# A change to a kernel

A Trainium2 kernel in Tile. Each change is traced through the code before it is run; then its result is given, and at the end why.

## The inputs

From the reference program:

~~~python
D_MODEL = 1024
BATCH = 1
SEQ = 2048
DEPTH = 1
PLE_DIM = 256
MIX_WIDTH = D_MODEL
GDN_WIDTH = MIX_WIDTH // 2
HGRN_WIDTH = MIX_WIDTH - GDN_WIDTH
HEAD_DIM = 128
GDN_HEADS = GDN_WIDTH // HEAD_DIM
HGRN_HEADS = HGRN_WIDTH // HEAD_DIM
CONV_WIDTH = 4
GDN_CHUNK = 64
HGRN_CHUNK = 16
D_FF = 4 * D_MODEL
EPS = 1e-6
OFF_GDN_QKV = 0
OFF_GDN_Z = OFF_GDN_QKV + 3 * GDN_WIDTH
OFF_GDN_A = OFF_GDN_Z + GDN_WIDTH
OFF_GDN_B = OFF_GDN_A + GDN_HEADS
OFF_HG_F = OFF_GDN_B + GDN_HEADS
OFF_HG_I = OFF_HG_F + HGRN_WIDTH
OFF_HG_Q = OFF_HG_I + HGRN_WIDTH
OFF_HG_G = OFF_HG_Q + HGRN_WIDTH
IN_COLS = OFF_HG_G + HGRN_WIDTH
kernel_name = 'hymba_gdn_hgrn2_sandwich_ple'
_drawn_inputs = setup_inputs
def setup_inputs(seed: int = 0) -> dict:
    key = jax.random.key(seed)
    ks = jax.random.split(key, 20)
    f32 = jnp.float32
    nrm = lambda k, shape, scale: scale * jax.random.normal(k, shape, f32)
    gain = lambda k, shape: 1.0 + 0.02 * jax.random.normal(k, shape, f32)
    return {
        'x': jax.random.normal(ks[0], (BATCH, SEQ, D_MODEL), f32),
        'p': jax.random.normal(ks[1], (DEPTH, BATCH, SEQ, PLE_DIM), f32),
        'pre_mix_norm': gain(ks[2], (DEPTH, D_MODEL)),
        'w_in': nrm(ks[3], (DEPTH, D_MODEL, IN_COLS), D_MODEL ** -0.5),
        'gdn_conv': nrm(ks[4], (DEPTH, CONV_WIDTH, 3 * GDN_WIDTH), CONV_WIDTH ** -0.5),
        'gdn_a_log': jnp.log(jax.random.uniform(ks[5], (DEPTH, GDN_HEADS), f32, 1.0, 16.0)),
        'gdn_dt_bias': nrm(ks[6], (DEPTH, GDN_HEADS), 0.1),
        'gdn_norm': gain(ks[7], (DEPTH, HEAD_DIM)),
        'hgrn_lb_logits': nrm(ks[8], (DEPTH, HGRN_WIDTH), 1.0),
        'hgrn_norm': gain(ks[9], (DEPTH, HEAD_DIM)),
        'w_out': nrm(ks[10], (DEPTH, MIX_WIDTH, D_MODEL), MIX_WIDTH ** -0.5),
        'post_mix_norm': gain(ks[11], (DEPTH, D_MODEL)),
        'pre_mlp_norm': gain(ks[12], (DEPTH, D_MODEL)),
        'w_mlp_up': nrm(ks[13], (DEPTH, D_MODEL, D_FF), D_MODEL ** -0.5),
        'w_mlp_down': nrm(ks[14], (DEPTH, D_FF, D_MODEL), D_FF ** -0.5),
        'post_mlp_norm': gain(ks[15], (DEPTH, D_MODEL)),
        'w_ple_proj': nrm(ks[16], (DEPTH, PLE_DIM, D_MODEL), PLE_DIM ** -0.5),
        'ple_norm': gain(ks[17], (DEPTH, D_MODEL)),
        'w_ple_gate': nrm(ks[18], (DEPTH, D_MODEL, D_MODEL), D_MODEL ** -0.5),
    }
def setup_inputs(seed=0):
    import zlib
    import numpy as np
    out = dict(_drawn_inputs(seed))
    spreads = {}
    factors = {'gdn_a_log': 4.188,
     'gdn_dt_bias': 8.0,
     'gdn_norm': 21.2,
     'hgrn_norm': 15.867,
     'post_mix_norm': 10.544,
     'pre_mlp_norm': 14.339,
     'post_mlp_norm': 18.501,
     'ple_norm': 36.394}
    for name, (base, spread) in spreads.items():
        noise = np.random.default_rng([zlib.crc32(name.encode()), seed]).standard_normal(out[name].shape)
        drawn = base * np.exp(spread * noise) if base else spread * noise
        out[name] = __import__('jax').numpy.asarray(drawn.astype(out[name].dtype))
    for name, factor in factors.items():
        out[name] = (out[name] * factor).astype(out[name].dtype)
    return out
~~~

## The kernel

This version passes the check below. Parts that the changes do not touch are left out, as marked.

~~~python
from contextlib import ExitStack
from functools import partial
import numpy as np
import concourse.bass as bass
import concourse.tile as tile
from concourse import mybir
from concourse._compat import with_exitstack
F32 = mybir.dt.float32
F32R = mybir.dt.float32r
BF16 = mybir.dt.bfloat16
U32 = mybir.dt.uint32
AF = mybir.ActivationFunctionType
ALU = mybir.AluOpType
AX = mybir.AxisListType
PSUM = bass.MemoryType.PSUM
DRAM = bass.MemoryType.DRAM
P = 128
T = 2048
D = 1024
KD = D // P
QT = 512
NQ = T // QT
NC = QT // P
# ... lines 24 to 33 left out
N_ROWS = R_CONV + 48
C_IDENT, C_NEG, C_UNIT, C_MASK = 0, 1, 3, 4
N_CONST = C_MASK + len(LEVELS)
OUT_STEPS = (1, 5) + tuple(range(7, 15)) + (15, 25)
MLP_STEPS = (1, 5) + tuple(range(7, 25, 2))
A_STEPS = ((3, 6, 7, 8, 9, 10, 12, 14) + tuple(range(16, 24)) + (24, 26, 28, 30, 32, 34, 36)
           + tuple(o for c in range(38, 50, 3) for o in (c, c + 1.5, c + 2))
# ... lines 41 to 47 stand in the diff
LAST = 44
def constants():
    j = np.arange(P)[:, None]
    i = np.arange(P)[None, :]
    c = np.zeros((P, N_CONST, P), np.float32)
    c[:, C_IDENT] = (i == j)
    c[:, C_NEG] = np.where(j <= i, 0.0, -1e30)
    c[:, C_NEG + 1] = np.where((NB - 1 - j // SB) * SB + j % SB <= i, 0.0, -1e30)
# ... lines 56 to 64 left out
def trunk(ctx, tc, x, xT, pT, vecs, w_in, w_ab, gdn_a_log, gdn_dt_bias, w_out, w_up, w_down,
          w_ple, w_gate, consts, out):
    nc = tc.nc
    V, S, G, PE = nc.vector, nc.scalar, nc.gpsimd, nc.tensor
    c0 = ctx.enter_context(tc.tile_pool(name="c0", bufs=1))
    ra = ctx.enter_context(tc.tile_pool(name="ra", bufs=10))
    wctx = ctx.enter_context(ExitStack())
    wp = wctx.enter_context(tc.tile_pool(name="wp", bufs=3, side="right"))
    st = ctx.enter_context(tc.tile_pool(name="st", bufs=2))
    cp = ctx.enter_context(tc.tile_pool(name="cp", bufs=1))
    ones = cp.tile([P, P], F32R, name="ones")
    sm = ctx.enter_context(tc.tile_pool(name="sm", bufs=3))
    sm.tile([P, 16], F32, tag="pad", name="pad", bufs=1)
    dr = ctx.enter_context(tc.tile_pool(name="dr", bufs=1, space=DRAM))
    pm = ctx.enter_context(tc.tile_pool(name="pm", bufs=2, space=PSUM))
    pp = ctx.enter_context(tc.tile_pool(name="pp", bufs=4, space=PSUM))
    ph = pp
    po = ctx.enter_context(tc.tile_pool(name="po", bufs=2, space=PSUM))
    def bank(name, pool=None):
        return (pool or pm).tile([P, QT], F32, tag="ps", name=name)
    def blk(c):
        return slice(c * P, (c + 1) * P)
    mixers = ctx.enter_context(ExitStack())
    cm = mixers.enter_context(tc.tile_pool(name="cm", bufs=1))
    cst = cm.tile([P, N_CONST, P], F32, name="cst")
    rows = cp.tile([N_ROWS, P], F32, name="rows")
    dec = c0.tile([4, 2], F32, name="dec")
    ident = cst[:, C_IDENT, :]
    negm = cst[:, C_NEG : C_NEG + 2, :]
    unit = cst[:, C_UNIT, :].rearrange("p (g i) -> p g i", i=SB)
    mask = [cst[:, C_MASK + n, : P if n else P // 2] for n in range(len(LEVELS))]
# ... lines 96 to 106 left out
    def vectors():
        ps = bank("ps_rows")
        PE.transpose(ps[:, :N_ROWS], rows, ident[:N_ROWS, :N_ROWS])
        V.tensor_copy(cols, ps[:, :N_ROWS])
        V.tensor_scalar(ple_w, cols[:, R_PLE : R_PLE + KD], 0.5, None, ALU.mult)
        V.tensor_tensor(lb, lg, lg, ALU.subtract)
        S.activation(lb, lb, AF.Exp)
        V.reciprocal(lb1, lb)
        V.tensor_tensor(lb, lb, lb1, ALU.mult)
        V.tensor_tensor(lb, lb, lb, ALU.subtract)
        V.tensor_scalar(ha, lb, -0.5, 0.5, ALU.mult, ALU.add)
        V.tensor_scalar(hna, ha, -1.0, None, ALU.mult)
        V.tensor_tensor(hb, lb, ha, ALU.add)
        S.activation(nexpa, dec[:, 0:1], AF.Exp)
        V.tensor_scalar(nexpa, nexpa, -1.0, None, ALU.mult)
    mhalf = c0.tile([P, NC], F32, name="mhalf")
    V.memset(mhalf, -0.5)
    one = cm.tile([P, P], F32, name="one")
    V.memset(one, 1.0)
    V.tensor_copy(ones, one)
    def rsqrt(v):
        G.tensor_tensor(v, v, mhalf, ALU.pow)
    def split(t, eng, raw):
        S.activation(t[:, 0], raw, AF.Copy)
# ... lines 131 to 133 left out
        raw = wp.tile([P, k, P], F32, tag="raw", name=f"raw_{name}", bufs=2)
# ... lines 135 to 146 left out
    def gemm(ps, terms):
        n = len(terms)
        for i, (a, b) in enumerate(terms):
            PE.matmul(ps, a, b, start=i == 0, stop=i == n - 1)
    def project(ps, w, xt):
        terms = []
        for k, xk in enumerate(xt):
            terms += [(w[:, 0, k, :], xk[:, 0, :]), (w[:, 0, k, :], xk[:, 1, :]), (w[:, 1, k, :], xk[:, 0, :])]
        gemm(ps, terms)
    def operand(pool, src, name, scale=None, rsb=None, raw=None, stage=None):
        if raw is None:
            raw = stage.tile([P, QT], F32, tag="ld", name=f"raw_{name}", bufs=2)
            nc.sync.dma_start(raw, src)
        if scale is not None:
            V.scalar_tensor_tensor(raw, raw, scale, rsb, ALU.mult, ALU.mult)
        t = pool.tile([P, 2, QT], F32R, tag="ring", name=name)
# ... lines 163 to 166 left out
    def split_in_place(t):
        S.activation(t[:, 0], plain(t), AF.Copy)
# ... lines 169 to 178 left out
    def spread(m, name):
        rd = dr.tile([1, QT], F32, name=f"rd_{name}")
        nc.sync.dma_start(rd.rearrange("o (p n) -> (o p) n", n=NC), m)
        return rd
    def spread_load(rd, name, pool=None, tag="rsb", bufs=2):
        rsb = (pool or st).tile([P, QT], F32, tag=tag, name=f"rsb_{name}", bufs=bufs)
        nc.sync.dma_start(rsb, rd.broadcast_to([P, QT]))
        return rsb
    def row_norm(acc, scale, eps, name):
        out = []
        for _ in norm_steps(acc, scale, eps, name, out.append):
            pass
        return out[0]
    def tok(q):
        return slice(q * QT, (q + 1) * QT)
# ... lines 194 to 198 left out
    def norm_steps(acc, scale, eps, name, done, pool=None):
# ... lines 200 to 202 left out
        ps = bank(f"nrm_{name}", pool or pp)
        PE.matmul(ps, ones, hl[:, 0, :], start=True, stop=False)
        PE.matmul(ps, ones, hl[:, 1, :], start=False, stop=True)
        row = acc[0:1, :]
        S.activation(row, ps[0:1, :], AF.Copy)
# ... lines 208 to 213 left out
        V.tensor_scalar(m, m, scale, eps, ALU.mult, ALU.add)
# ... lines 215 to 219 left out
    def stage_ple(i, name):
        raw = wp.tile([P, KD, P], F32, tag="raw", name=f"raw_{name}", bufs=2)
        nc.sync.dma_start(raw.rearrange("p (d k) n -> p d k n", k=2),
                          w_ple[4 * i : 4 * i + 4].rearrange("d p k n -> p d k n"))
        def ready(eng):
            w = wp.tile([P, 2, KD, P], F32R, tag="whl", name=f"w_{name}")
            for half in range(2):
                sl = slice(half * KD // 2, (half + 1) * KD // 2)
                split(w[:, :, sl], eng, raw[:, sl])
            return w
        return ready
    def embed(q, d, w, pt, pool=None):
        ps = bank(f"mme_{q}_{d}", pool)
        project(ps, w[:, :, 2 * (d % 4) : 2 * (d % 4) + 2], pt)
        return ps
    def evacuate(q, d, ps, accs, pool, bufs, sq=None):
        e = pool.tile([P, QT], F32, tag="ld", name=f"e{q}_{d}", bufs=bufs)
        S.activation(e, ps, AF.Copy)
        accs[q] = squares(accs[q], ps, d, f"e{q}", scratch=sq)
        return lambda: nc.sync.dma_start(ed[q][d], e)
    def embed_tile(q, d, w, pt, accs, pool, bufs):
        return evacuate(q, d, embed(q, d, w, pt), accs, pool, bufs)
    ctx.enter_context(tc.manual_schedule(engines={mybir.EngineType.PE}))
    x_r, xts, accs = {}, {0: []}, {0: None, 1: None}
# ... lines 244 to 248 left out
    def mix_operands(q):
        xin[q] = []
        for k in range(KD):
            t = next_pool().tile([P, 2, QT], F32R, tag="ring", name=f"mixT{q}_{k}")
            nc.sync.dma_start(plain(t), mixd[q][k])
            split_in_place(t)
            xin[q].append(t)
# ... lines 256 to 260 left out
            raw = wp.tile([P, KD, P], F32, tag="raw", name=f"raw_out{j}", bufs=2)
            nc.sync.dma_start(raw, w_out[order[j][1]])
            staged_out[j] = raw
    def ready_out(j):
# ... lines 265 to 271 left out
        raw = staged_out.pop(j)
        if q < RAW:
            split(w, V, raw)
        else:
            nc.sync.dma_start(w[:, 1].bitcast(F32), rests[d])
            S.activation(w[:, 0], raw, AF.Copy)
# ... lines 278 to 282 left out
    clock, agenda = [0], {}
    def tick():
        for gen in agenda.pop(clock[0], ()):
            next(gen, None)
        clock[0] += 1
    def half():
        for gen in agenda.pop(clock[0] - 0.5, ()):
            next(gen, None)
    def stage(name, src, k=KD):
        raw = wp.tile([P, k, P], F32, tag="raw", name=f"raw_{name}", bufs=2)
        nc.sync.dma_start(raw, src)
        def ready():
            w = wp.tile([P, 2, k, P], F32R, tag="whl", name=f"w_{name}")
            split(w, V, raw)
            return w
        return ready
    staged, split_w = {}, {}
    with ExitStack() as ectx:
        es = ectx.enter_context(tc.tile_pool(name="es", bufs=1))
        ET = mybir.EngineType
        with tc.manual_schedule(engines={ET.SP, ET.Activation, ET.DVE}):
# ... lines 304 to 330 stand in the diff
            def make(i):
                q, d = todo[i]
# ... lines 333 to 339 stand in the diff
            def scale(k):
                V.scalar_tensor_tensor(xraw[:, k], xraw[:, k], col(R_PREMIX + k), rsb, ALU.mult, ALU.mult)
            def ready_x0(k):
                t = ra.tile([P, 2, QT], F32R, tag="ring", name=f"xt0_{k}")
# ... lines 344 to 402 stand in the diff
        mp = mctx.enter_context(tc.tile_pool(name="mp", bufs=1))
        m2 = mctx.enter_context(tc.tile_pool(name="m2", bufs=2))
        def flat(t):
            return t.rearrange("p a b -> p (a b)")
        def mt(name, tag, bufs=1, shape=(P, NC, P)):
            return mp.tile(list(shape), F32, tag=tag, name=name, bufs=bufs)
        hist = mp.tile([P, 12, 3], F32, name="hist")
# ... lines 410 to 421 left out
        def x_scale(q):
            ss2 = sm.tile([P, 2, NC], F32, tag="ss2", name=f"ss2_x{q}")
            rows4 = x[tok(q), :].rearrange("(p c) d -> p c d", c=NC)
            halves, loaded = [(c, a) for c in range(NC) for a in range(2)], []
            for i in range(len(halves) + 1):
                if i < len(halves):
                    c, a = halves[i]
                    t = m2.tile([P, QT], F32, tag="ld", name=f"xs{q}_{c}_{a}", bufs=2)
                    nc.sync.dma_start(t, rows4[:, c, a * QT : (a + 1) * QT])
                    loaded.append(t)
                if i:
                    c, a = halves[i - 1]
                    t = loaded.pop(0)
                    S.activation(t, t, AF.Square, accum_out=ss2[:, a, c : c + 1])
                yield
            ss = c0.tile([P, NC], F32, tag="ss", name=f"ss_x{q}", bufs=2)
            V.tensor_tensor(ss, ss2[:, 0, :], ss2[:, 1, :], ALU.add)
            V.tensor_scalar(ss, ss, 1.0 / D, EPS, ALU.mult, ALU.add)
            rsqrt(ss)
            yield
            x_r[q] = spread(ss, f"x{q}")
        def decays(ps, q):
            gb = mt(f"gb_{q}", "gb", 1, (36, QT))
            sp = m2.tile([4, QT], F32, tag="tmp", name=f"sp_{q}")
            se = m2.tile([4, QT], F32, tag="th", name=f"se_{q}")
            S.activation(sp, ps[0:4, :], AF.Identity, bias=dec[:, 1:2])
            V.memset(gb, 0.0)
            S.activation(gb[32:36, :], ps[32:36, :], AF.Tanh, scale=0.5)
            V.tensor_scalar(gb[32:36, :], gb[32:36, :], 0.5, 0.5, ALU.mult, ALU.add)
            V.scalar_tensor_tensor(se, sp, -1.0, sp, ALU.mult, ALU.max)
            S.activation(se, se, AF.Exp, scale=-1.0)
# ... lines 453 to 460 stand in the diff
            nc.sync.dma_start(gd, gb[0:4, :])
            yield
            back = mt(f"gbb_{q}", "gbb", 1, (36, QT // 2))
            V.tensor_copy(back.rearrange("p (n b i) -> p n b i", b=NB, i=SB), odd_back(gb))
            ps = bank(f"ps_gb_{q}", ph)
            for c in range(NC):
                PE.transpose(ps[:, c * 36 : (c + 1) * 36], back[:, blk(c // 2)] if c % 2 else gb[:, blk(c)],
                             ident[:36, :36])
            gcol = sm.tile([P, NC, 36], F32, tag="gcol", name=f"gcol_{q}", bufs=2)
            V.tensor_copy(gcol.rearrange("p c n -> p (c n)"), ps[:, : NC * 36])
            V.tensor_scalar(gcol[:, :, 4:8], gcol[:, :, 0:4], -1.0, None, ALU.mult)
            decay[q][1] = gcol
# ... lines 473 to 479 left out
        def conv_silu(ps, j, name, tag, bufs, back):
            acc = m2.tile([P, QT], F32, tag="tmp", name=f"acc_{name}")
            S.activation(acc, ps, AF.Copy, scale=col(R_CONV + 36 + j))
            S.activation(hist[:, j, :], ps[:, QT - 3 :], AF.Copy)
# ... lines 484 to 494 left out
            call(clock[0] + 1, last)
# ... lines 496 to 504 left out
        def turned(src, name, pool=None):
            ps = bank(f"t_{name}", pool)
            for c in range(NC):
                PE.transpose(ps[:, blk(c)], src[:, blk(c)], ident)
# ... lines 509 to 513 left out
        def finish(q, h, pso, zt, extra, eps, n):
            og = st.tile([P, QT], F32, tag="late", name=f"og_{n}")
            sq = st.tile([P, QT], F32, tag="acc", name=f"osq_{n}", bufs=3)
            S.activation(sq, pso, AF.Square, scale=P ** -0.5)
# ... lines 518 to 521 left out
            yield from norm_steps(sq, 1.0, eps, n, rd.append)
            yield
            rsb = spread_load(rd[0], n)
            yield
            V.scalar_tensor_tensor(og, og, col(R_GNORM if h < 4 else R_HNORM), rsb, ALU.mult, ALU.mult)
# ... lines 527 to 529 left out
        def rows_of(g):
            return slice(g * SB, (g + 1) * SB)
        def gdn_mixer(q, h, live):
            n = f"g{q}_{h}"
            gf = mt(f"gf_{n}", "gf")
            nc.sync.dma_start(flat(gf), decay[q][0][h : h + 1, :].broadcast_to([P, QT]))
            yield
# ... lines 537 to 542 stand in the diff
            S.activation(cd, glast, AF.Exp)
            V.tensor_tensor(tail, glast, gc, ALU.subtract)
            S.activation(tail, tail, AF.Exp)
            e = mt(f"e_{n}", "e")
            V.tensor_tensor(by_pair(e), by_pair(gf), negm[:, None].broadcast_to([P, NC // 2, 2, P]), ALU.add)
# ... lines 548 to 553 stand in the diff
            rk = sm.tile([P, NC], F32, tag="rk", name=f"rk_{n}")
            cc = sm.tile([P, NC], F32, tag="cc", name=f"cc_{n}")
            ncc = sm.tile([P, NC], F32, tag="ncc", name=f"ncc_{n}")
            inv = sm.tile([P, NC], F32, tag="inv", name=f"inv_{n}")
            psk = turned(kT, f"k{n}", pp)
            ktail = mt(f"kt_{n}", "ktail", 2)
            for c in range(NC):
                junk = m2.tile([P, P], BF16, tag="jk", name=f"jk_{n}_{c}")
                S.activation(junk, psk[:, blk(c)], AF.Square, accum_out=ssk[:, c : c + 1])
            for c in range(NC):
                S.activation(ktail[:, c, :], psk[:, blk(c)], AF.Copy, scale=tail[:, c : c + 1])
# ... lines 565 to 569 left out
            V.tensor_tensor(cc, rk, rk, ALU.mult)
            V.tensor_tensor(cc, cc, beta, ALU.mult)
            V.tensor_scalar(ncc, cc, -1.0, None, ALU.mult)
            V.tensor_tensor(inv, ssk, rk, ALU.mult)
            yield
            qT = live.pop("q")
            q2 = m2.tile([P, QT], F32, tag="q2", name=f"q2_{n}")
            S.activation(q2, qT, AF.Square, scale=(EPS * P) ** 0.5)
            u = mt(f"u_{n}", "u")
            qk = mt(f"qk_{n}", "qk", 2)
            for c in range(0, NC, 2):
                ps = bank(f"kk_{n}_{c}", pp).rearrange("p (a b i) -> p a b i", a=2, b=2)
                for a in range(2):
                    sl = blk(c + a)
                    PE.matmul(ps[:, a, 0, :], kT[:, sl], kT[:, sl], start=True, stop=True)
                    PE.matmul(ps[:, a, 1, :], kT[:, sl], qT[:, sl], start=True, stop=True)
# ... lines 586 to 591 left out
            V.tensor_tensor(even(kT), even(kT), even(flat(gf)), ALU.mult)
            V.tensor_tensor(odd(kT), odd(kT), odd_back(flat(gf)), ALU.mult)
            V.tensor_tensor(qT, qT, flat(gf), ALU.mult)
            kg, qg = kT, qT
            yield
            psv = turned(live.pop("v"), f"v{n}", pp)
            vt = mt(f"vt_{n}", "vt", 2)
            S.activation(flat(vt), psv, AF.Copy)
# ... lines 600 to 605 left out
            for g in range(NB):
                S.activation(um[5][rows_of(g), :, rows_of(g ^ 1)], up[rows_of(g), :, g % 2, rows_of(g ^ 1)], AF.Copy)
            for a in range(2):
                S.activation(um[6][halves[a], :, halves[1 - a]], up[halves[a], :, a, halves[1 - a]], AF.Copy)
            sys = mt(f"sys_{n}", "sys", 1, (P, SB, SB))
            nc.sync.dma_start(
                flat(sys), ud.rearrange("c b j i -> (c b) (j i)")[:, None, :].broadcast_to([NC * NB, GR, SB * SB]))
# ... lines 613 to 628 left out
                    yield
            xd = dr.tile([NC, NB, SB, SB], F32, name=f"xd_{n}")
            nc.sync.dma_start(xd.rearrange("c b (g j) i -> (c b g) (j i)", g=GR), flat(xs))
            yield
            xt = mt(f"xt_{n}", "xt", 1, (P, NC, P // 2))
            xn = mt(f"xn_{n}", "xn", 1, (P, NC, P // 2))
            G.memset(xt, 0.0)
# ... lines 636 to 642 stand in the diff
                    PE.matmul(out[:, p], lhsT[:, p], rhs[:, p], start=True, stop=True)
            def two(t):
                return t.rearrange("p (n two) i -> p n (two i)", two=2)
            def pair_bank(name):
                return bank(f"{name}_{n}", pp)[:, : QT // 2].rearrange("p (a i) -> p a i", a=2)
            psp = pair_bank("psp5")
            pairs(psp, um[5], two(xn))
            for g in range(NB):
                S.activation(part[5][rows_of(g), :, rows_of(g ^ 1)], psp[rows_of(g), :, rows_of(0 if g % 2 else 3)],
                             AF.Copy)
            yield
            psx, pst = pair_bank("psx5"), pair_bank("pst5")
            pairs(psx, two(xt), part[5])
            pairs(pst, part[5], two(xt))
            for g, to in ((1, 0), (2, 1)):
                V.tensor_copy(by_pair(xn)[rows_of(g), :, g // 2, rows_of(to)], psx[rows_of(g), :, rows_of(3 * to)])
            for g in range(NB):
                at_b = rows_of(1 + g % 2)
                S.activation(two(xt)[rows_of(g), :, at_b], pst[rows_of(g), :, at_b], AF.Copy)
            yield
            psp = pair_bank("psp6")
            pairs(psp, um[6], two(xn))
            for a in range(2):
                S.activation(part[6][halves[1 - a], :, halves[a]], psp[halves[1 - a], :, halves[a]], AF.Copy)
            yield
            psd = pair_bank("psd6")
            pairs(psd, part[6], two(xt))
            xf = by_pair(xt_full)
            for a in range(2):
                S.activation(xt_full[halves[a], :, halves[a]], xt[halves[a]], AF.Copy)
            for a in range(2):
                S.activation(xf[halves[a], :, a, halves[1 - a]], psd[halves[a], :, halves[a]], AF.Copy)
            yield
            pso = bank(f"pso_{n}", po)
            for c in range(NC):
                s = state[h]
                psa = bank(f"psa_{n}_{c}", pp)[:, :P]
                PE.matmul(psa, kg[:, blk(c)], s, start=True, stop=True)
                r = m2.tile([P, P], F32, tag="r", name=f"r_{n}_{c}", bufs=1)
                V.scalar_tensor_tensor(r, vt[:, c, :], inv[:, c : c + 1], psa, ALU.mult, ALU.subtract)
                yield
# ... lines 684 to 690 stand in the diff
                s2 = mp.tile([P, P], F32, tag=f"S{h}", name=f"S_{n}_{c}", bufs=2)
                V.scalar_tensor_tensor(s2, s, cd[:, c : c + 1], pss, ALU.mult, ALU.add)
                PE.matmul(pso[:, blk(c)], s, qg[:, blk(c)], start=True, stop=False)
                PE.matmul(pso[:, blk(c)], w, qk[:, c, :], start=False, stop=True)
                state[h] = s2
                yield
            yield from finish(q, h, pso, live.pop("z"), q2, EPS * EPS * P, n)
# ... lines 698 to 704 left out
        def fold(dst, src, func, scale=1.0):
            for odd in range(2):
                t = src.rearrange("p (n two t) -> p n two t", two=2, t=P)[:, :, odd]
                S.activation(dst[:, odd * QT // 2 : (odd + 1) * QT // 2].rearrange("p (n t) -> p n t", t=P),
                             t[:, :, ::-1] if odd else t, func, scale=scale)
        def hgrn_mixer(q, h, live):
            n = f"h{q}_{h}"
            f, qk, v, zt = (live.pop(x) for x in ("f", "qk", "v", "z"))
            qq, k = qk[:, 0], qk[:, 1]
            att = mt(f"att_{n}", "att")
            columns_of = flat(att)
# ... lines 716 to 721 left out
            S.activation(by_half(both[:, 0], 1), side(qq, QT, 1, True), AF.Copy)
# ... lines 723 to 728 left out
            S.activation(by_half(both[:, 1], 2), side(qq, QT, 2, True), AF.Copy)
            yield
            for lev, s in enumerate(LEVELS):
# ... lines 732 to 735 left out
                if lev == 1:
                    ps0 = bank(f"at_{n}_d", ph)[:, : QT // 2]
                    PE.matmul(ps0, one, own, start=True, stop=True)
                    ps1 = bank(f"at_{n}_{lev}", ph).rearrange("p (c n) -> p c n", c=NC)
                    for c in range(NC):
                        PE.matmul(ps1[:, c, :], k[:, blk(c)], both[:, :, c * P // 2 : (c + 1) * P // 2],
                                  start=True, stop=True)
                    chunks = ps1.rearrange("p (a b) n -> p a b n", a=2)
                    eye = bass.AP(ident.tensor, ident.offset, [list(ident.ap[0]), [1, 2], [0, 2], [2, P // 2], [1, 1]])
# ... lines 745 to 749 left out
                else:
                    ps = bank(f"at_{n}_{lev}", ph)[:, : QT // 2].rearrange("p (a b n) -> p a b n", a=2, b=2)
                    for c in range(2):
                        queries = bass.AP(qq.tensor, qq.offset + c * P + s,
                                          [list(qq.ap[0]), [QT // 2 - s, 2], [2 * s, P // (2 * s)], [1, s]])
                        PE.matmul(ps[:, :, c, :], keys[:, blk(c)], queries, start=True, stop=True)
                late, early = (side(g, nb, 1, x).broadcast_to([P, 2, m, s]) for x in (True, False))
                V.tensor_tensor(side(k, QT, s, False), side(k, QT, s, False), late, ALU.mult)
                if 2 * s < P:
                    keys = m2.tile([P, QT // 2], F32, tag="keys", name=f"keys_{n}_{lev}")
                    S.activation(keys.rearrange("p (n a s) -> p a n s", a=2, s=2 * s), side(k, QT, 2 * s, False), AF.Copy)
# ... lines 761 to 771 left out
            S.activation(flat(kt), turned(k, f"hk{n}", ph), AF.Copy)
            yield
            pso = bank(f"pso_{n}", po)
            for c in range(NC):
# ... lines 776 to 778 left out
                pss = bank(f"pss_{n}_{c}", ph)
                PE.matmul(pss[:, :P], kt[:, at_c, :], v[:, at_c, :], start=True, stop=True)
                s2 = mp.tile([P, P], F32, tag=f"S{4 + h}", name=f"S_{n}_{c}", bufs=2)
                V.scalar_tensor_tensor(s2, s, g[:, at_c : at_c + 1], pss[:, :P], ALU.mult, ALU.add)
                PE.matmul(pso[:, blk(c)], s, qq[:, blk(at_c)][:, way], start=True, stop=False)
                PE.matmul(pso[:, blk(c)], v[:, at_c, :], att[:, at_c, way], start=False, stop=True)
# ... lines 785 to 795 left out
        def to_f(ps, q, h, g, b):
# ... lines 797 to 801 left out
            S.activation(f, th, AF.Identity, scale=ha[:, h : h + 1], bias=hb[:, h : h + 1])
            S.activation(qk[:, 1], th, AF.Identity, scale=hna[:, h : h + 1], bias=ha[:, h : h + 1])
            b["f"], b["qk"] = f, qk
        def to_i(ps, q, h, g, b):
            iT = m2.tile([P, QT], F32, tag="tmp", name=f"iT_h{q}_{h}")
            fold(iT, ps, AF.Copy)
            b["i"] = iT
        def turn_i(q, h, b):
            n = f"h{q}_{h}"
            v = m2.tile([P, NC, P], F32, tag="v", name=f"v_{n}", bufs=2)
            S.activation(flat(v), turned(b.pop("i"), f"i{n}", ph), AF.Copy)
            b["v"] = v
            yield
        def to_hq(ps, q, h, g, b):
            fold(b["qk"][:, 0], ps, AF.Silu)
        def to_hg(ps, q, h, g, b):
# ... lines 818 to 823 stand in the diff
                agenda.setdefault(t + o, []).append(gen)
        def call(t, fn):
            def once():
                fn()
                yield
            at(t, once(), (0,))
        STEPS = SPT = 3
        for q in range(NQ):
            works.append((f"ab{q}", "ab", w_ab, q, None, None, None, None))
            for h in range(4):
                g, b = {}, {}
                t = SPT * len(works)
                for j, then in KINDS:
                    works.append((f"{j}_{q}_{h}", f"in{j + h}", w_in[j + h], q, h, then, g, b))
                a_steps, b_steps = (A_LAST, B_LAST) if (q, h) == (NQ - 1, 3) else (A_STEPS, B_STEPS)
                if h:
                    a_steps = A_AHEAD + a_steps[2:]
                at(t, gdn_mixer(q, h, g), a_steps)
                at(t, turn_i(q, h, b), I_STEPS)
                at(t, hgrn_mixer(q, h, b), b_steps)
        last = t + LAST
        def stage_work(j):
            if j < len(works) and works[j][3] == 0:
                staged[j] = stage(works[j][0], works[j][2])
        def split_work(j):
            if j < len(works):
                split_w[j] = staged.pop(j)() if j in staged else reload(works[j][1], works[j][0])
        def keep_work(j):
            if works[j][3] == 0:
                keep(works[j][1], split_w[j])
        def load_x(q):
            rsb = spread_load(x_r[q], f"x{q}", m2, "rsx", 1)
            raws = {}
            def load(k):
                raws[k] = m2.tile([P, QT], F32, tag="ld", name=f"raw_xt{q}_{k}", bufs=2)
                nc.sync.dma_start(raws[k], xT[blk(k), tok(q)])
            def scale(k):
                V.scalar_tensor_tensor(raws[k], raws[k], col(R_PREMIX + k), rsb, ALU.mult, ALU.mult)
            def ready(k):
                t = ra.tile([P, 2, QT], F32R, tag="ring", name=f"xt{q}_{k}")
                split(t, V, raws.pop(k))
                xts[q].append(t)
# ... lines 866 to 869 left out
            for k in (2, 4):
                t = wp.tile([P, 2, QT], F32, tag="raw", name=f"raw_xt{q}_{k}", bufs=2)
                nc.sync.dma_start(t, xT[k * P : (k + 2) * P, tok(q)].rearrange("(k p) t -> p k t", p=P))
                raws[k], raws[k + 1] = t[:, 0], t[:, 1]
            for k in (0, 1):
                scale(k)
# ... lines 876 to 878 left out
            for k in range(2, KD):
                scale(k)
# ... lines 881 to 886 left out
        def down_sums(g):
            a = [wp.tile([P, 2, QT], F32, tag="raw", name=f"wd{g}_{i}", bufs=2) for i in range(2)]
            for i in range(2):
                nc.sync.dma_start(a[i].rearrange("p c n -> p (c n)"), w_down[blk(g + i * FF // P // 2), :])
# ... lines 891 to 905 left out
        for g, t in enumerate(starts):
            at(t, down_sums(g), (0, 4, 6, 10))
        for q in range(1, NQ):
            at(per_q * (q - 1) + 30, x_scale(q), range(0, 22, 2))
            at(per_q * q, load_x(q), range(-9, 0))
            call(per_q * q, boundary)
        for q in range(2):
            at(0, norm_steps(accs[q], 1.0 / D, EPS, f"e{q}", partial(ple_r.__setitem__, q)),
               [9 + 6 * q + i for i in (0, 2, 4, 5, 6)])
        with tc.manual_schedule(engines={mybir.EngineType.SP}):
            assert (works[1][0], works[0][2]) == ("4_0_0", w_ab)
            stage_work(2)
            for j, (name, key, src, q, h, then, g, b) in enumerate(works):
# ... lines 919 to 921 left out
                ps = bank(f"mm_{name}")
                w, xt = split_w.pop(j), xts[q]
                terms = []
                for k, xk in enumerate(xt):
                    terms += [(w[:, 0, k, :], xk[:, 0, :]), (w[:, 0, k, :], xk[:, 1, :]), (w[:, 1, k, :], xk[:, 0, :])]
                nt = len(terms)
                for s in range(SPT):
                    for i in range(s * nt // SPT, (s + 1) * nt // SPT):
                        if i == (2 * s + 1) * nt // (2 * SPT):
# ... lines 931 to 937 stand in the diff
            qs = (2, 3)
            ple = [stage_ple(i, f"pleb{i}") for i in range(2)]
            pts = {q: [operand(ra, pT[blk(k), tok(q)], f"pT{q}_{k}", stage=m2) for k in range(2)] for q in qs}
            ple = [w(V) for w in ple]
            fill = [(q, d) for q in qs for d in range(KD)]
            accs, store = {q: None for q in qs}, None
            at(clock[0], mix_operands(0), (1, 2, 3, 4, 6, 7, 9, 11))
            call(clock[0] + 2, partial(stage_out, 0))
            call(clock[0] + 5, partial(ready_out, 0))
            call(clock[0] + 6, partial(stage_out, 1))
            call(clock[0] + 13, partial(ready_out, 1))
            call(clock[0] + 14, partial(stage_out, 2))
            held = {}
            def first_outs():
                for j in range(2):
                    ps = held[j] = bank(f"mmo_0_{j}")
                    w = ready.pop(j)
                    for i in range(3 * KD):
                        k, term = i // 3, i % 3
                        PE.matmul(ps, w[:, term // 2, k, :], xin[0][k][:, term % 2, :], start=i == 0, stop=i == 3 * KD - 1)
# ... lines 958 to 960 left out
            while clock[0] <= last or len(held) < 2 or 1 in ready:
                if fill:
                    q, d = fill.pop(0)
                    new = embed_tile(q, d, ple[d // 4], pts[q], accs, m2, 2)
# ... lines 965 to 967 left out
                    if d == KD - 1:
                        at(clock[0], norm_steps(accs[q], 1.0 / D, EPS, f"e{q}", partial(ple_r.__setitem__, q)),
# ... lines 970 to 979 left out
    second.append(ctx.enter_context(tc.tile_pool(name="rb", bufs=18, reuse_waits="tile")))
    f2 = ctx.enter_context(tc.tile_pool(name="f2", bufs=1, reuse_waits="tile"))
    octx = ctx.enter_context(ExitStack())
    tp = octx.enter_context(tc.tile_pool(name="tp", bufs=2, reuse_waits="tile"))
    beat = [0]
    def later(gen, offsets):
        for o in offsets:
            agenda.setdefault(clock[0] + o, []).append(gen)
    def mm(ps, a, b, start, stop):
# ... lines 989 to 991 left out
        PE.matmul(ps, a, b, start=start, stop=stop)
    def product(ps, w, xt, start=True, stop=True):
        terms = []
        for wk, xk in zip(w, xt):
# ... lines 996 to 1008 left out
    def rstd_steps(acc, scale, eps, name, done, pool=None, home=None, wait=False):
# ... lines 1010 to 1012 left out
        ps = bank(f"nrm_{name}", pool or pp)
        PE.matmul(ps, ones, hl[:, 0, :], start=True, stop=False)
        PE.matmul(ps, ones, hl[:, 1, :], start=False, stop=True)
        r = home() if home else st.tile([P, QT], F32, tag="rsb", name=f"r_{name}", bufs=2)
        t = st.tile([P, QT], F32, tag="sq", name=f"rr_{name}", bufs=1)
        V.tensor_scalar(acc, ps, scale, eps, ALU.mult, ALU.add)
        S.activation(r, acc, AF.Ln)
        S.activation(r, r, AF.Exp, scale=-0.5)
# ... lines 1021 to 1027 left out
    def row_of(rows, q):
        def store(r):
            rows[q] = dr.tile([1, QT], F32, name=f"row{len(kept_rows)}")
            kept_rows.append(rows[q])
# ... lines 1032 to 1034 left out
    def residual(q, y_of, rsb, skip, gain, dst, name, sums=None):
# ... lines 1036 to 1038 left out
        for d in range(KD):
# ... lines 1040 to 1044 left out
            V.scalar_tensor_tensor(y, y, col(gain + d), rsb, ALU.mult, ALU.mult)
            V.tensor_tensor(y, y, xk, ALU.add)
            put = dst[d], y
            if sums is not None:
                total = squares(total, y, d, f"{sums}{q}")
# ... lines 1050 to 1053 left out
    def normed(q, ys, acc, skip, gain, dst, name, sums=None, pool=None):
        rd = []
        yield from rstd_steps(acc, 1.0 / D, EPS, f"{name}{q}", rd.append, pool)
        total = yield from residual(q, lambda d: ys[d], rd[0], skip, gain, dst, name, sums)
        if sums is not None:
            yield from rstd_steps(total, 1.0 / D, EPS, f"{sums}{q}", partial(h1_r.__setitem__, q), pool,
                                  lambda: tp.tile([P, QT], F32, tag="rsn", name=f"rn{q}"))
    o_r = {}
    def passed(q):
        rsb = spread_load(o_r[q], f"po{q}")
# ... lines 1064 to 1067 left out
        total = yield from residual(q, y_of, rsb, lambda d: xT[blk(d), tok(q)], R_POSTMIX, h1d[q], "p", "h")
        yield from rstd_steps(total, 1.0 / D, EPS, f"h{q}", row_of(h1_r, q), po, wait=True)
    def summed(q):
# ... lines 1071 to 1077 left out
        yield from rstd_steps(total, 1.0 / D, EPS, f"o{q}", row_of(o_r, q), po, wait=True)
# ... lines 1079 to 1083 left out
    def moving(half, n, k, raw):
        x = next_pool().tile([P, 2, QT], F32R, tag="ring", name=f"t{n}_{half}_{k}")
        split(x, V, raw)
        tops[half][n].append(x)
# ... lines 1088 to 1099 left out
    def up_operands(half, rsb):
# ... lines 1101 to 1104 left out
        for k in range(KD // 2):
# ... lines 1106 to 1109 left out
            for b, s, kk in ((b12, 1, k), (b22, 1, k + KD // 2), (b11, 0, k), (b21, 0, k + KD // 2)):
# ... lines 1111 to 1113 left out
                V.scalar_tensor_tensor(b(), b(), col(R_PREMLP + kk), rsb[s], ALU.mult, ALU.mult)
# ... lines 1115 to 1132 left out
    def once(make):
        kept = []
        def get():
            if not kept:
                kept.append(make())
# ... lines 1138 to 1150 left out
    for j, (q, d) in enumerate(order):
# ... lines 1152 to 1160 left out
            u_raw = [wp.tile([P, 2, QT], F32, tag="raw", name=f"u_raw{i}", bufs=2) for i in range(2)]
# ... lines 1162 to 1180 left out
        if j in held:
            ps = held.pop(j)
        else:
            ps = bank(f"mmo_{q}_{d}", pp)
            product(ps, columns(ready.pop(j)), xin[q])
        y = ytile(f"yo{q}_{d}") if q < 2 else tp.tile([P, QT], F32, tag="stg", name=f"yo{q}_{d}")
        S.activation(y, ps, AF.Copy)
# ... lines 1188 to 1191 left out
        ys.append(y)
        if d == KD - 1 and q < 2:
            later(normed(q, ys, acc, lambda d, q=q: xT[blk(d), tok(q)], R_POSTMIX, h1d[q], "o", "h"), OUT_STEPS)
# ... lines 1195 to 1200 left out
    octx.close()
    ctx.enter_context(tc.manual_schedule(engines={mybir.EngineType.SP}))
    bp = []
    def block(name):
        return bp[0].tile([P, 2, KD // 2, P], F32R, tag="blk", name=name)
# ... lines 1206 to 1253 left out
    def down_quadrant(i, j, g):
        return w_down[blk(g + NG * j), i * D // 2 : (i + 1) * D // 2]
# ... lines 1256 to 1271 left out
    def up(half, g, x, between, together=False):
# ... lines 1273 to 1279 left out
        pools = (pp, pp, pm, po, pp, pp, pm, po)
        seven = (("11", "11"), ("12", "21"), ("2", "2"), ("3", "3"), ("22", "4"), ("1", "1"), ("4", "22"))
        for i, (w, m) in enumerate(seven):
            for gen in between.get(i, ()):
                next(gen, None)
            if i == 2 and stored:
                next(stored.pop(0), None)
# ... lines 1287 to 1289 left out
            if together and i == 2:
                rest = seven[2:]
                sums = [bank(f"u{w}_{n}", pool) for (w, m), pool in zip(rest, pools[2:])]
                for k in range(KD // 2):
                    for ps, (w, m) in zip(sums, rest):
                        product(ps, columns(x[w])[k : k + 1], t[m][k : k + 1], k == 0, k == KD // 2 - 1)
            if together and i >= 2:
                ps = sums[i - 2]
            else:
                ps = bank(f"u{w}_{n}", pools[i])
                product(ps, columns(x[w]), t[m])
            if i == 0:
                c["u"] = ytile(f"u_{n}")
                S.activation(c["u"], ps, AF.Copy)
# ... lines 1304 to 1322 left out
        stored.append(gen)
# ... lines 1324 to 1330 left out
    ring = {}
    def down_pair(half, j):
# ... lines 1333 to 1336 left out
        a = bp[0].tile([P, 2, QT], F32R, tag="blk", name=f"da_{half}_{j}")
# ... lines 1338 to 1340 left out
        else:
            raw = plain(a)
            tile, at = sumd[wn, g]
            nc.sync.dma_start(raw, tile[:, at * QT : (at + 1) * QT])
        b = bp[0].tile([P, 2, QT], F32R, tag="blk", name=f"db_{half}_{j}")
# ... lines 1346 to 1348 left out
        ring[half, j] = a, b
# ... lines 1350 to 1353 left out
    def down(half, between):
# ... lines 1355 to 1357 left out
        def close(s, tiles):
            for d, t in enumerate(tiles):
                acc[s] = squares(acc[s], t, f"{len(y)}_{d}", f"y{qs[s]}", G)
# ... lines 1361 to 1364 left out
        def copies(ps, n):
            y[n] = [ytile(f"y{n}_{half}_{d}") for d in range(4)]
            for t, b in zip(y[n], ps):
                S.activation(t, b, AF.Copy)
        def sums(ps, n, m):
# ... lines 1370 to 1373 left out
        for i, (wn, hn) in enumerate(DOWN):
            first = STRASSEN_DOWN or i % 2 == 0
            final = STRASSEN_DOWN or i % 2 == 1
            if first:
                odd = (i if STRASSEN_DOWN else i // 2) % 2
                ps = [bank(f"d{half}_{i}_{d}", (pm, pm, po, po)[d] if odd else pp) for d in range(4)]
            for g in range(NG):
                j = i * NG + g
                if j == 2:
                    next(stored.pop(0), None)
# ... lines 1384 to 1386 left out
                a, b = ring.pop((half, j))
                for d in range(4):
                    mm(ps[d], a[:, 0, blk(d)], b[:, 0, :], first and g == 0, False)
                    mm(ps[d], a[:, 0, blk(d)], b[:, 1, :], False, False)
                    mm(ps[d], a[:, 1, blk(d)], b[:, 0, :], False, final and g == NG - 1)
            if STRASSEN_DOWN:
                if i == 0:
                    copies(ps, "u")
                elif i == 1:
                    sums(ps, "11", "u")
                    close(0, y["11"])
                elif i == 2:
                    sums(ps, "u", "u")
                elif i == 3:
                    sums(ps, "22", "u")
# ... lines 1402 to 1423 left out
            t = next_pool().tile([P, 2, QT], F32R, tag="ring", name=f"h2T{q}_{k}")
# ... lines 1425 to 1450 left out
    bp.append(ctx.enter_context(tc.tile_pool(name="bp", bufs=10, side="right", reuse_waits="tile")))
# ... lines 1452 to 1491 left out
        t = bp[0].tile([P, 2, QT], F32, tag="blk", name=f"eg{q}_{d}")
# ... lines 1493 to 1495 left out
    rsb = {q: spread_load(ple_r[q], f"pg{q}", None, "acc", 3) for q in (0, 1)}
    es, puts = {(q, 0): embedded(q, 0, rsb[q]) for q in (0, 1)}, []
    for half in range(2):
# ... lines 1499 to 1502 left out
        for d in range(KD):
# ... lines 1504 to 1507 left out
            if d + 1 == KD and half == 0:
                rsb = {q: spread_load(ple_r[q], f"pg{q}", None, "acc", 3) for q in (2, 3)}
# ... lines 1510 to 1537 left out
def kernel(x, p, pre_mix_norm, w_in, gdn_conv, gdn_a_log, gdn_dt_bias, gdn_norm, hgrn_lb_logits,
# ... lines 1539 to 1551 left out
        ("w_in", tiles(np.concatenate([w[:, :2048], w[:, 2056:]], axis=1))),
        ("w_ab", tiles(ab)[0]),
# ... lines 1554 to 1559 left out
    for name, v in given:
        v = np.ascontiguousarray(v)
        arrays[f"in_{name}_dram"] = v
        args.append(nc.dram_tensor(f"in_{name}_dram", v.shape, mybir.dt.from_np(v.dtype),
                                   kind="ExternalInput").ap())
    args.append(nc.dram_tensor("out_0_dram", (D, T), F32, kind="ExternalOutput").ap())
# ... lines 1566 to 1569 left out
~~~

## The check

Each version is built for the chip and then run in the instruction-level simulator with its race detector on. The run must end, and the outputs must be finite and agree with the reference within bounds. A version can fail by a data race, a semaphore race, a deadlock, NaN or inf, wrong values, a read of memory that it has not written, or a refusal by the build. The simulator fills memory that was never written with NaN and refuses most reads of bytes that still belong to an earlier tile. Tile gives a tile its slot at its first write; tiles of one tag take their slots in the order in which the code first writes them, while other ready work may be reordered; a deadlock over slots is found when the kernel is built.

## Change 1, to the kernel above

~~~diff
--- before.py
+++ after.py
@@ -41,7 +41,7 @@
            + (50, 52, 54, 56, 57, 58, 60, 61))
 I_STEPS = (22,)
 B_STEPS = (24, 26, 28, 30, 32, 34, 36, 38, 40, 42, 43, 44, 45, 46, 48, 50, 52, 53, 54, 56, 57)
-A_AHEAD = (-8, -6)
+A_AHEAD = (-8, -5)
 A_LAST = (A_STEPS[:16] + (24, 25, 27, 28, 29, 30, 31) + tuple(range(32, 44))
           + (44, 46, 48, 49, 50, 51, 53, 54))
 B_LAST = tuple(range(24, 38)) + (39, 41, 42, 43, 44, 46, 47)
@@ -304,27 +304,28 @@
             ple0 = stage_ple(0, "plea0")
             praw = [es.tile([P, 2, QT], F32, name=f"praw{q}") for q in range(2)]
             nc.sync.dma_start(praw[0], pT[:, tok(0)].rearrange("(k p) t -> p k t", p=P))
-            rows4 = x[tok(0), :].rearrange("(p c) d -> p c d", c=NC)
+            rows4 = x[tok(0), :].rearrange("(c p) d -> p c d", c=NC)
             xs = es.tile([P, NC, D], F32, name="xs")
             for c in range(0, NC, 2):
                 nc.sync.dma_start(xs[:, c : c + 2], rows4[:, c : c + 2])
             nc.sync.dma_start(praw[1], pT[:, tok(1)].rearrange("(k p) t -> p k t", p=P))
-            ple1 = stage_ple(1, "plea1")
             nc.sync.dma_start(ident, consts[:, C_IDENT])
             nc.sync.dma_start(rows, vecs)
+            ple1 = stage_ple(1, "plea1")
             xraw = es.tile([P, KD, QT], F32, name="xraw")
-            def load_x0(k):
+            for k in range(0, KD, 2):
                 nc.sync.dma_start(xraw[:, k : k + 2],
                                   xT[k * P : (k + 2) * P, tok(0)].rearrange("(k p) t -> p k t", p=P))
-            load_x0(0)
-            load_x0(2)
+            staged[0] = stage("ab0", w_ab)
             nc.sync.dma_start(dec[:, 0:1], gdn_a_log.rearrange("o h -> h o"))
             nc.sync.dma_start(dec[:, 1:2], gdn_dt_bias.rearrange("o h -> h o"))
+            staged[1] = stage("4_0_0", w_in[4])
+            nc.sync.dma_start(cst[:, C_NEG:], consts[:, C_NEG:])
             ss = c0.tile([P, NC], F32, tag="ss", name="ss_x0", bufs=2)
             def token_squares(c):
                 S.activation(xs[:, c], xs[:, c], AF.Square, accum_out=ss[:, c : c + 1])
             todo = [(0, d) for d in range(4)] + [(1, d) for d in range(4)] + [(q, d) for d in range(4, KD) for q in range(2)]
-            homes = (pm, pm, pp, pp, pp, pp, po, po, pp, pp, pp, pp, po, po, pp, pp)
+            homes = (pm, pm, pp, pp, pp, pp, po, pp, pp, pp, pp, po, pp, pp, pp, pp)
             ple, pts, sums, stores = [ple0(V), None], [None, None], {}, []
             def tokens(q):
                 pts[q] = [operand(ra, None, f"pT{q}_{k}", raw=praw[q][:, k]) for k in range(2)]
@@ -333,7 +334,7 @@
                 sums[i] = embed(q, d, ple[d // 4], pts[q], homes[i])
             def take(i):
                 q, d = todo[i]
-                stores.append(evacuate(q, d, sums.pop(i), accs, es, 12,
+                stores.append(evacuate(q, d, sums.pop(i), accs, es, 10,
                                        lambda: es.tile([P, QT], F32, tag="sqe", name=f"sqe_{i}", bufs=3)))
             def put():
                 stores.pop(0)()
@@ -344,59 +345,60 @@
                 split(t, V, xraw[:, k])
                 xts[0].append(t)
             tokens(0)
-            make(0)
-            make(1)
-            tokens(1)
+            for i in range(4):
+                make(i)
             token_squares(0)
             token_squares(1)
-            make(2)
-            make(3)
             take(0)
-            take(1)
             token_squares(2)
             token_squares(3)
             V.tensor_scalar(ss, ss, 1.0 / D, EPS, ALU.mult, ALU.add)
             rsqrt(ss)
-            x_r[0] = spread(ss, "x0")
-            rsb = spread_load(x_r[0], "x0")
-            staged[0] = stage("ab0", w_ab)
-            load_x0(4)
-            load_x0(6)
-            for i in range(4, 8):
+            tokens(1)
+            vectors()
+            for i in range(4, 7):
                 make(i)
-            vectors()
+            take(1)
+            diag = es.tile([P, NC, P], F32, name="diag")
+            for c in range(NC):
+                V.tensor_scalar(diag[:, c], ident, ss[:, c : c + 1], None, ALU.mult)
+            rsb = bank("ps_rsb", po)
+            for c in range(NC):
+                PE.matmul(rsb[:, blk(c)], one, diag[:, c], start=True, stop=True)
             take(2)
+            make(7)
+            ple[1] = ple1(V)
+            scale(0)
+            scale(1)
+            ready_x0(0)
             take(3)
-            ple[1] = ple1(V)
-            staged[1] = stage("4_0_0", w_in[4])
-            nc.sync.dma_start(cst[:, C_NEG:], consts[:, C_NEG:])
-            for i in range(8, 12):
+            for i in range(8, 11):
                 make(i)
+                scale(i - 6)
+                ready_x0(i - 7)
                 take(i - 4)
                 put()
             split_w[0] = staged.pop(0)()
+            make(11)
+            scale(5)
+            ready_x0(4)
+            take(7)
             make(12)
+            scale(6)
+            ready_x0(5)
+            take(8)
             make(13)
-            scale(0)
-            scale(1)
-            ready_x0(0)
-            take(8)
+            scale(7)
+            ready_x0(6)
+            take(9)
             make(14)
-            scale(2)
-            ready_x0(1)
-            take(9)
+            ready_x0(7)
+            split_w[1] = staged.pop(1)()
+            take(10)
             make(15)
-            for k in range(2, KD):
-                if k + 1 < KD:
-                    scale(k + 1)
-                ready_x0(k)
+            for i in range(11, 16):
+                take(i)
                 put()
-                if k == 4:
-                    split_w[1] = staged.pop(1)()
-                if k in (5, 7):
-                    take(10 + (k - 5) // 2)
-            for i in range(12, 16):
-                take(i)
             while stores:
                 put()
     with mixers as mctx:
@@ -453,8 +455,13 @@
             S.activation(se, se, AF.Ln, bias=1.0)
             V.scalar_tensor_tensor(sp, sp, 0.0, se, ALU.max, ALU.add)
             V.tensor_scalar(sp, sp, nexpa, None, ALU.mult)
+            behind = ExitStack()
+            if q:
+                yield
+                behind.enter_context(tc.issue_after(turns[-1]))
             for c in range(NC):
                 V.tensor_tensor_scan(gb[0:4, blk(c)], one[0:4, :], sp[:, blk(c)], 0.0, ALU.mult, ALU.add)
+            behind.close()
             gd = dr.tile([4, QT], F32, name=f"gd{q}")
             decay[q] = [gd, None]
             yield
@@ -537,6 +544,9 @@
             gcol = decay[q][1]
             gc = gcol[:, :, h : h + 1].rearrange("p c o -> p (c o)")
             beta = gcol[:, :, 32 + h : 33 + h].rearrange("p c o -> p (c o)")
+            behind = ExitStack()
+            if copies:
+                behind.enter_context(tc.issue_after(copies[-1]))
             cd = sm.tile([P, NC], F32, tag="cd", name=f"cd_{n}")
             tail = sm.tile([P, NC], F32, tag="tail", name=f"tail_{n}")
             glast = gf[:, :, P - 1]
@@ -548,6 +558,7 @@
             for c in range(NC):
                 S.activation(e[:, c, :], e[:, c, :], AF.Exp, bias=gcol[:, c, 4 + h : 5 + h])
             S.activation(gf, gf, AF.Exp)
+            behind.close()
             yield
             kT = live.pop("k")
             ssk = sm.tile([P, NC], F32, tag="ssk", name=f"ssk_{n}")
@@ -636,7 +647,7 @@
             for g in range(NB):
                 nc.sync.dma_start(xt[rows_of(g), :, rows_of(g % 2)], xd[:, g].rearrange("c j i -> j c i"))
             yield
-            V.transpose(flat(xn), flat(xt))
+            turns.append(V.transpose(flat(xn), flat(xt)).ins)
             yield
             def pairs(out, lhsT, rhs):
                 for p in range(2):
@@ -684,7 +695,7 @@
                 psb = bank(f"psb_{n}_{c}", pp)[:, :P]
                 PE.matmul(psb, xt_full[:, c, :], r, start=True, stop=True)
                 w = m2.tile([P, P], F32, tag="w", name=f"w_{n}_{c}")
-                S.activation(w, psb, AF.Copy, scale=cc[:, c : c + 1])
+                copies.append(S.activation(w, psb, AF.Copy, scale=cc[:, c : c + 1]).ins)
                 yield
                 pss = bank(f"psc_{n}_{c}", pp)[:, :P]
                 PE.matmul(pss, ktail[:, c, :], w, start=True, stop=True)
@@ -818,6 +829,7 @@
             b["z"] = gate(ps, f"gh{q}_{h}")
         KINDS = ((4, to_k), (0, to_q), (8, to_v), (12, to_z), (16, to_f), (20, to_i), (24, to_hq), (28, to_hg))
         decay = {}
+        copies, turns = [], []
         works = []
         def at(t, gen, offsets):
             for o in offsets:
@@ -931,7 +943,7 @@
                             half()
                         PE.matmul(ps, *terms[i], start=i == 0, stop=i == nt - 1)
                     if s == SPT - 1 and h is None:
-                        at(clock[0], decays(ps, q), (0, 2, 4, 5) if q else (0, 2, 5))
+                        at(clock[0], decays(ps, q), (0, 2.5, 3, 5) if q else (0, 2, 5))
                     tick()
                     if s == SPT - 1 and h is not None:
                         then(ps, q, h, g, b)
~~~

### Trace

**1. Hunks.**
- `A_AHEAD` second offset goes from -6 to -5: timing of `gdn_mixer` only.
- Prologue loads: `rows4` becomes `"(c p) d"`. `ple1`, `ab0`, `dec`, `4_0_0` and `cst[:, C_NEG:]` move on the SP queue. All `xraw` loads are issued at once. `homes` is rewritten (pm, pp, po banks).
- `take`: tag `ld` of `es` goes from 12 to 10 slots.
- Prologue body: the order of `make`, `take`, `scale` and `ready_x0` changes. `spread`/`spread_load` is replaced by `diag` (SBUF, [128,4,128]) and a `ps_rsb` bank in po.
- `decays`: `issue_after(turns[-1])` and one more `yield`; offsets become (0, 2.5, 3, 5).
- `gdn_mixer`: `issue_after(copies[-1])`; `V.transpose` and the `w` copy are recorded in lists.

**2. Does the new rstd broadcast give the right column for each token?**
With `(c p)`, `ss[p, c]` belongs to token c·128+p. `diag[:, c]` is `ident` times `ss[:, c]`, so diag[p,i] is ss[i,c] when p=i and zero elsewhere. The matmul of `one` against it gives rsb[m, c·128+i] = ss[i,c], which is token c·128+i. `xraw` columns come from `xT[..., tok(0)]` in natural order, so they agree. The old `(p c)` order served the `spread` layout, and that call is gone for q=0. `x_r[0]` is no longer written. Its printed reader is `load_x`, queued by `for q in range(1, NQ)`, so index 0 is not needed there.

**3. Operands of that broadcast.**
`one` is memset before this block. `ident` is loaded by `nc.sync.dma_start(ident, ...)` before its first use. `diag[:, c]` is written by VectorE before the matmul. Each matmul writes 128 fp32 columns, and all four fill one 2 KiB bank. They are closed single groups on disjoint columns, so clearing bits harms none of them. `scale(k)` now reads `rsb` from PSUM together with one SBUF tensor. The Trainium skill's page on PSUM allows a VectorE instruction at most one PSUM tensor input, and this has exactly one. Legal.

**4. SP order and the `raw` slots (tag `raw`, 2 slots).**
First writes are ordered ple0, ple1, ab0, 4_0_0. ab0 waits for the ple0 split, made by `ple0(V)` when `ple` is built. 4_0_0 waits for `ple1(V)`, which follows `vectors()`. `vectors()` needs `rows` and `dec`, and both DMAs stand before 4_0_0 on SP. No cycle there.

**5. `ld` at 10 slots.**
The loop over i=8..10 takes 4, 5, 6 and puts three times. Up to `take(10)`, 11 tiles are taken and 3 put, so at most 8 are held. After that each take is followed by a put. Ten slots suffice.

**6. PSUM slots along the new order.**
- pm: sums 0 and 1, then `ps_rows`. It needs sum 0's bank, and `take(0)` stands before `vectors()`.
- po: sum 6, `ps_rsb`, sum 11. Sum 11 needs bank 6, and `take(6)` is the take of the i=10 trip, before `make(11)`.
- pp (4 banks): the order is 2, 3, 4, 5, 7, 8, 9, 10, 12, 13, 14, 15. So 7 needs 2 taken, 8 needs 3, 9 needs 4, 10 needs 5, 12 needs 7, 13 needs 8, 14 needs 9, 15 needs 10.

In text order every one of those takes precedes its make. In particular `take(9)` stands just before `make(14)`. On PSUM alone the order is sound, but `make(14)` depends on `take(9)`, and step 7 uses this.

**7. Does the ring in `ra` hold enough tiles?**
`ra` has `bufs=10`. Tag `ring` is used by `operand(ra, ...)`, which makes two tiles per q in `tokens(q)`, and by `ready_x0`, one per k. First writes run pT0_0, pT0_1, pT1_0, pT1_1, then xt0_0 to xt0_7, twelve in all. The four pT tiles and xt0_0..xt0_5 fill the ten slots. xt0_6 needs a release.

The `xts[0]` tiles are read by the projections after this block, so none is released here. A release must come from a pT tile.

`todo` indices: 8=(0,4), 9=(1,4), 10=(0,5), 11=(1,5), 12=(0,6), 13=(1,6), 14=(0,7), 15=(1,7). The last reader of `pts[0]` is therefore `make(14)`, and of `pts[1]` `make(15)`. No pT tile is free before `make(14)` has run.

**8. Where is xt0_6 first written?**
The changed lines run:
`make(13)`, `scale(7)`, `ready_x0(6)`, `take(9)`, `make(14)`, `ready_x0(7)`.
`ready_x0(6)` calls `split`, whose first line is `S.activation(t[:, 0], raw, AF.Copy)`, on ScalarE. `take(9)` calls `evacuate`, whose first instruction is `S.activation(e, ps, AF.Copy)`, also on ScalarE.

Can the scheduler move `take(9)` ahead? The block is under `tc.manual_schedule(engines={ET.SP, ET.Activation, ET.DVE})`, and PE is under the outer one, so ScalarE and TensorE keep the written order. In that written order, nothing later on ScalarE overtakes a waiting split.

The chain is:
- the ScalarE split of xt0_6 waits for a ring slot, hence for the matmuls of `make(14)`;
- `make(14)` writes a fresh pp bank, and the four banks are held by sums 9, 10, 12 and 13, the oldest freed only by `take(9)`;
- the copy of `take(9)` stands behind the split of xt0_6 on ScalarE.

That is a closed cycle.

**9. Could an earlier bank free it?**
At that point takes done in ScalarE order are 0 to 8 (`take(8)` follows `ready_x0(5)`). The pp sums made but not taken are 9, 10, 12, 13, exactly four. Sum 14's home is `homes[14]`, which is pp; the new tuple puts po only at 6 and 11. No spare bank exists. In the former code `ready_x0(6)` came after `make(15)`, so both pT pairs were already done with; the move ahead is what creates the cycle.

**10. Remaining hunks, briefly.**
`turns[-1]` is read only if `q` is nonzero, after q=0's mixers have been queued with earlier ticks. `copies[-1]` is guarded by `if copies`. Both edges point to earlier instructions on the same engine. Offset 2.5 is popped by `half()` at key `clock[0] - 0.5`, a key form `A_STEPS` already uses with 1.5. Whether the -5 offset shifts a slot need depends on left-out lines. Tag `whl` (3 slots): `split_w[1]` is the fourth and needs ple0's tile, last read by `make(7)`, long before.

**11. Weighing.**
The broadcast, operand legality and ordering hints hold. The ring shortage in the prologue is independent of data and timing: twelve ring tiles are needed from ten slots, the eleventh is wanted before `make(14)`, and ScalarE's fixed order places the enabling `take(9)` behind it. The forecast is a deadlock over slots, met when the kernel is built, before any value can be computed.

Verdict before the run: it deadlocks (chance of passing: 4 in 100).

### Result

The version deadlocked.

~~~text
DeadlockException: Deadlock detected!
Tile xt0_6_491 (needed by I-492, InstActivation from kernel.py::130) is waiting for a slot of tag 'ring' of pool 'ra' (bufs=10); all of that tag's slots are held by pT0_0_271, pT0_1_274, pT1_0_315, pT1_1_318, xt0_0_390, xt0_1_406, xt0_2_422, xt0_3_439, xt0_4_459, xt0_5_475.
Tile raw_8_0_0_606 (needed by I-607, InstDMACopy from kernel.py::293) is waiting for a slot of tag 'raw' of pool 'wp' (bufs=2); all of that tag's slots are held by raw_0_0_0_601, raw_4_0_0_262.
Tile mme_0_7_499 (needed by I-500, InstMatmult from kernel.py::150) is waiting for a slot of tag 'ps' of pool 'pp' (bufs=4); all of that tag's slots are held by mme_0_5_431, mme_0_6_467, mme_1_4_414, mme_1_6_483.
If the tiles on a line above must be live at the same time, raise bufs= for their tag or give some of them another tag.
  line 1578, in kernel: with tile.TileContext(nc) as tc:
~~~

## Trying a fix

Steps 7 to 9 found this fault. The message's `xt0_6_491` is their eleventh `ring` tile against bufs=10, and `mme_0_7_499` is sum 14, short of a bank among `pp`'s four. The split must follow `take(9)` and `make(14)`, which frees both pT0 tiles.

~~~diff
--- before.py
+++ after.py
@@ -390,7 +390,7 @@
             make(13)
             scale(7)
-            ready_x0(6)
             take(9)
             make(14)
+            ready_x0(6)
             ready_x0(7)
             split_w[1] = staged.pop(1)()
~~~

`take(9)` now frees a `pp` bank, `make(14)` then ends the use of both pT0 tiles, and those two slots serve `xt0_6` and `xt0_7`. `take(10)` still precedes `make(15)`. At most nine `ld` tiles are held out of ten. No new tile is added. The remaining risk lies in the later hunks of the mixers, where `sp` lives longer across ticks and some lines are left out. Chance of passing: 87 in 100.

The patched version passed the check.

The patched version passed, so the slot cycle is gone and no second fault shows in the simulator; it was not run on a chip. The patch cures the fault for the check. It gives up only some room to split `xt0_6` early, and that split still precedes `make(15)`. Directly after `take(9)` would likely serve too, untried. The hunks in the mixers passed with the whole and are not proven alone.

## Why change 1 failed

The deciding rule is in the check's description and the message: a tile needs a free slot at its first write. A slot is free only once every use of its old tile is done; here the last uses of the pT0 tiles, in `make(14)`, waited through a bank of `pp` for a ScalarE copy that stood behind that same write. Before change 1, `ready_x0(6)` came after `make(15)`, so all four pT tiles had had their last reader by then.

On a chip. The build stops while the instructions are being ordered, so no program exists and nothing reaches a chip.

The trace in hindsight. The forecast was right. Step 7 decided it, with `make(14)` as the last reader of `pts[0]`; steps 8 and 9 closed the cycle through ScalarE and the pp banks. Step 6 points to the wrong place: step 8, not step 7, uses the dependence of `make(14)` on `take(9)`. Recounting `ld` (at most 8 held up to `take(10)`) and the po order agrees.

The patched version passed with the broadcast, the `issue_after` edges, the -5 offset and the 2.5 offset unchanged. The doubt in step 10 that rested on left-out lines is thereby settled for the whole version in the simulator.

To carry over. When code is reordered so that tiles of one tag are made earlier, count first writes against `bufs=` and find the last use of each older tile. Then check whether that use stands behind the new write, or waits, directly or through other tiles and engines, for something that does.
